# A change to a kernel

A Trainium2 kernel in raw Bass. Each change is traced through the code before it is run; then its result is given, and at the end why.

## The inputs

From the reference program:

~~~python
D_MODEL = 1024
BATCH = 1
SEQ = 1024
DEPTH = 2
CTX_LEN = 256
GRID_W = 64
D_BRANCH = D_MODEL // 2
N_EVEN = (DEPTH + 1) // 2
N_ODD = DEPTH // 2
POOL_WINDOWS = (2, 4, 8, 16)
POOL_GROUP = D_BRANCH // len(POOL_WINDOWS)
SHORT_CONV_W = 3
RWKV_HEAD = 64
RWKV_HEADS = D_BRANCH // RWKV_HEAD
D_DECAY_LORA = 32
D_AAA_LORA = 32
D_GATE_LORA = 96
CONF_CONV_W = 31
EVEN_IN = 6 * D_BRANCH
ODD_IN = 8 * D_BRANCH
NORM_EPS = 1e-6
LNX_EPS = 64e-5
CONF_LN_EPS = 1e-5
_first_inputs = first_inputs
_narrow_inputs = first_inputs
DEPTH_2 = 1
N_ATT_HEADS = 8
ATT_HEAD_DIM = 64
ATT_WIDTH = N_ATT_HEADS * ATT_HEAD_DIM
KV_LATENT = 128
IDX_HEADS = 4
IDX_DIM = 64
TOPK_MAX = 256
Q_BLOCK = 128
N_MLP_GROUPS = 8
MLP_GROUP_DIM = 64
MLP_WIDTH = N_MLP_GROUPS * MLP_GROUP_DIM
CHUNK = 128
MIX_WIDTH = ATT_WIDTH + MLP_WIDTH
D_FF = 2816
DEEPNORM_ALPHA = float((2 * DEPTH_2) ** 0.25)
DEEPNORM_BETA = float((8 * DEPTH_2) ** -0.25)
LN_EPS = 1e-5
_first_inputs_2 = second_inputs
def setup_inputs(seed=0):
    out = dict(first_inputs(seed))
    for name, value in second_inputs(seed + 1).items():
        if name != "x":
            out[name + "_2"] = value
    return out
def setup_inputs(seed=0):
    import zlib
    import numpy as np
    out = dict(_drawn_inputs(seed))
    spreads = {}
    factors = {'kv_norm_g_2': 2.745}
    for name, (base, spread) in spreads.items():
        noise = np.random.default_rng([zlib.crc32(name.encode()), seed]).standard_normal(out[name].shape)
        drawn = base * np.exp(spread * noise) if base else spread * noise
        out[name] = __import__('jax').numpy.asarray(drawn.astype(out[name].dtype))
    for name, factor in factors.items():
        out[name] = (out[name] * factor).astype(out[name].dtype)
    return out
~~~

## The kernel

This version passes the check below. Parts that the changes do not touch are left out, as marked.

~~~python
from contextlib import ExitStack, contextmanager
import itertools
import concourse.bass as bass
import numpy as np
from concourse import mybir
P = 128
D = 1024
KD = D // P
SEQ = 1024
CTX = 256
T = SEQ + CTX
DB = 512
JB = DB // P
# ... lines 14 to 27 left out
HALF = 64
# ... lines 29 to 42 left out
        self.base = 0
class Link:
# ... lines 45 to 51 left out
    def fori(self, n, per):
        self.sem.base += self.here
        self.here = 0
        with self.eng.Fori(0, n) as i:
            self.loop = i * per
            yield i
# ... lines 58 to 63 left out
def program(nc, A):
# ... lines 65 to 79 left out
    S_R, S_K, S_V, S_KK, S_LD0, S_A0, S_LD1, S_A1 = range(8)
    with root:
# ... lines 82 to 131 left out
        class Totals:
            def __init__(self, ctx, name, chunks, squares, groups, acc=None):
                self.chunks, self.squares, self.groups = chunks, squares, groups
                width = max(self.span(gi)[1] for gi in range(len(groups)))
                self.acc = sb(ctx, f"{name}_totals", [P, chunks[-1][0] + chunks[-1][1]]) if acc is None else acc
# ... lines 137 to 218 left out
        def in_turn(n_tiles, prepare, finish, primed=False, following=None):
            if not primed:
                for m in range(2):
                    prepare(m)
            yield
            for m in range(n_tiles):
                if m + 2 < n_tiles:
                    prepare(m + 2)
                finish(m)
                if m + 2 >= n_tiles and following:
                    prepare(m + 2)
                yield
# ... lines 231 to 236 left out
        class Cut:
            def __init__(self, src, parts, kt, chunks):
                self.src, self.parts, self.kt, self.chunks = src, parts, kt, chunks
            def count(self, c, k):
                return c * self.kt + k + 1
            def on_sp(self, sp):
                pass
            def on_pe(self, pe):
                pass
            def on_pool(self, pool):
                pass
            def lead_act(self, act):
                pass
            def lead_dve(self, dve):
                pass
            def await_rows(self, act, c, k):
                pass
# ... lines 254 to 259 left out
            def on_dve(self, dve, cs):
                for c in cs:
                    t, w = self.chunks[c]
                    for k in range(self.kt):
                        dve.wait_ge(high_ready.h, high_ready.base + self.count(c, k))
# ... lines 265 to 269 left out
        class LoadedCut(Cut):
            PIECES = ((0, 2, 0, 512), (2, 4, 0, 512), (4, 8, 0, 512), (0, 4, 512, T), (4, 8, 512, T))
            def on_sp(self, sp):
                for n, (k, end, t, stop) in enumerate(self.PIECES):
# ... lines 274 to 284 left out
        class Norm(Cut):
            def __init__(self, std, name, chunks, eps, centre, gain, bias, in_place, early):
# ... lines 287 to 289 left out
                self.early, self.t_buf, self.ahead = early, None, {}
            def at(self, q):
                return q.base + self.ahead.get(q, 0)
# ... lines 293 to 402 left out
            def on_act(self, act):
                for c, (t, w) in enumerate(self.chunks):
# ... lines 405 to 407 left out
                    for k in range(KD):
                        act.wait_ge(scaled.h, self.at(scaled) + self.count(c, k))
                        high = self.parts.high[:, k, t:t + w]
                        if self.bias is None:
# ... lines 412 to 418 left out
            def low(self, dve, c, k):
                t, w = self.chunks[c]
                dve.wait_ge(high_ready.h, high_ready.base + self.count(c, k))
                low, high = self.parts.low[:, k, t:t + w], self.parts.high[:, k, t:t + w]
                if self.bias is None:
# ... lines 424 to 443 left out
            def early_act(self, act, i, total):
# ... lines 445 to 449 left out
                elif i == 9:
# ... lines 451 to 464 left out
            def on_pool(self, pool):
                if not self.in_place or self.bias is None:
                    return
                for c, (t, w) in enumerate(self.chunks):
                    for k in range(KD):
                        pool.wait_ge(parts_ready.h, parts_ready.base + self.count(c, k))
                        x = xT[:, k, t:t + w]
                        nc.gpsimd.tensor_scalar(x, x, self.bias(k, c), None, ALU.add).then_inc(pool_step.h, 1)
            def await_bias(self, dve, k):
                if self.in_place and self.bias is not None:
                    dve.wait_ge(pool_step.h, pool_step.base + self.count(len(self.chunks) - 1, k))
            def end(self):
# ... lines 477 to 480 left out
                if self.in_place and self.bias is not None:
                    pool_step.base += n * KD
        def combine_stage(name, ring, w_dram, rhs, chunks, groups, update, squares, norm, primed, following, cut=Cut):
            items = [(gi, m) for gi in range(len(groups)) for m in range(KD)]
            n_items = len(items)
            with ExitStack() as ctx:
# ... lines 487 to 490 left out
                with nc.Block(name) as block:
# ... lines 492 to 500 left out
                    def _(act):
# ... lines 502 to 508 left out
                        next(steps)
# ... lines 510 to 515 left out
                    def _(dve):
# ... lines 517 to 530 left out
                        next(steps)
# ... lines 532 to 537 left out
                    def _(pe):
# ... lines 539 to 543 left out
                        for i, (gi, m) in enumerate(items):
# ... lines 545 to 547 left out
                            for c in groups[gi]:
                                t, w = chunks[c]
                                def ready(k):
                                    pe.wait_ge(parts_ready.h, parts_ready.base + head.count(c, k))
# ... lines 552 to 569 left out
        def deepnorm_update(m, t, w, at, alpha=ALPHA):
            x = xT[:, m, t:t + w]
            return nc.vector.scalar_tensor_tensor(x, x, alpha, PS[:, at:at + w], ALU.mult, ALU.add)
        def in_e_stage(ring, parts, head, following):
# ... lines 574 to 598 left out
            with ExitStack() as ctx:
# ... lines 600 to 611 left out
                with nc.Block("in_e") as block:
# ... lines 613 to 639 left out
                    def _(pe):
                        def product(m, c):
# ... lines 642 to 647 left out
                            def ready(k):
                                pe.wait_ge(parts_ready.h, parts_ready.base + head.count(c, k))
# ... lines 650 to 677 left out
                    def _(act):
                        def finish(m):
# ... lines 680 to 687 left out
                            elif q == VB:
# ... lines 689 to 691 left out
                            elif q == GB:
                                act.wait_ge(ya_ready.h, ya_ready.base + 3 * i + 3)
                                act.dma_start(y_out[i], ya).then_inc(ya_stored.h, 16)
                            elif q == ZB:
# ... lines 696 to 699 left out
                        next(steps)
# ... lines 701 to 709 left out
                    def _(dve):
# ... lines 711 to 720 left out
                        def finish(m):
# ... lines 722 to 752 left out
                            elif q == GC:
# ... lines 754 to 767 left out
                            elif q == GB:
# ... lines 769 to 771 left out
                            elif q == ZB:
# ... lines 773 to 785 left out
                        next(steps)
# ... lines 787 to 820 left out
        def mix_stage():
            NH = 2 * JB
            COPIES = 64 + NH
            with ExitStack() as ctx:
# ... lines 825 to 861 left out
                LOUT = (S_LD0, S_LD1, S_A0, S_A1)
                with nc.Block("mix") as block:
# ... lines 864 to 1028 left out
                    def _(pe):
                        def low_rank(j):
                            pe.wait_ge(M["mixed"], 3 * j + 3)
                            for c, (t, w) in enumerate(PAD_CHUNKS):
                                for n in range(2):
                                    lo = HALF * n
                                    last = nc.tensor.matmul(PS[lo:lo + HALF, t:t + w], low1[:, j, lo:lo + HALF],
# ... lines 1036 to 1108 left out
                                if i % 6 == 3:
                                    gate(j, 1)
                                    bonus_sums(j - 1)
                            spread(j)
                        bonus_sums(JB - 1)
            loaded.base += 32
            for q in u_in:
                q.base += 16
            for q in gz_in:
                q.base += 32
            for q in gz_stored + bon_stored:
                q.base += 16 * (JB // 2)
            for q in (bon_part, bon_made, bon_summed, bon_ready):
                q.base += JB
        def scan_stage():
# ... lines 1124 to 1131 stand in the diff
            T_DONE = 2 * 2 + 2 * 4 * (LEVELS - 1)
            X_DONE = 2 * 2 + 2 * 4 * (LEVELS - 2)
            XT_DONE = 2 * 4 * LEVELS
            M_STRICT, M_INCL, M_PAIR_T, M_EYE, M_QUAD, M_LEVELS = range(6)
            T_V, T_A, T_B, T_K = range(4)
            halves = [slice(0, HALF), slice(HALF, P)]
            with ExitStack() as ctx:
                tin = sb(ctx, "scan_tin", [P, 12, JB, P])
                AR = sb(ctx, "AR", [P, 2, 2, JB, NC, 2, HALF])
                Bc = sb(ctx, "Bc", [P, JB, NC, 2, HALF])
                Kc = sb(ctx, "Kc", [P, JB, NC, 2, HALF])
                Vc = sb(ctx, "Vc", [P, JB, NC, 2, HALF])
                cum = sb(ctx, "cum", [P, 2, JB, P])
                cex = sb(ctx, "cex", [P, 2, JB, P])
                E1 = sb(ctx, "E1", [P, 2, JB, P])
# ... lines 1147 to 1164 left out
                names = ("cum_ready", "exp_ready", "prepared", "v_ready", "transposed", "tok_ready", "products", "masked",
# ... lines 1166 to 1169 left out
                scan_stored, scan_in_sem = stored[0], slot_in[0]
                reset_in = slot_in[1]
                ld_in, akk_in, rkv_in = landed[0:2], landed[2], landed[3]
                kab = v("k_a", 0, 4).unsqueeze(2).to_broadcast([P, JB, P])
                units = [(j, h, d) for j in range(JB) for h in range(2) for d in range(2)]
                def own_half(c, d):
                    return c if d == 0 else 1 - c
                def tokens(c, d):
                    return halves[own_half(c, d)]
                def two_banks(b, w=512):
                    return PS[:, b * 512:(b + 2) * 512].rearrange("p (b n) -> p b n", b=2)[:, :, 0:w]
                def unit_at(j, h):
                    return h * JB + j
                def all_turns(body):
                    for g in range(LAST + 1):
                        body(g, g % 2, None if g < CTX_TURNS else g - CTX_TURNS)
                with nc.Block("scan") as block:
                    @block.sync
                    def _(sp):
# ... lines 1189 to 1208 stand in the diff
                        sp.dma_start(masks[:, :, :], A["masks"]).then_inc(loaded.h, 16)
                        load_first(5, S_A0, 1, fwd, akk_in)
                        load_first(3, S_KK, 1, fwd, akk_in)
                        load_first(11, S_A1, 1, bwd, akk_in)
                        load_first(9, S_KK, 1, bwd, akk_in)
                        load_first(0, S_R, 3, fwd, rkv_in)
                        load_first(6, S_R, 3, bwd, rkv_in)
                        sp.wait_ge(S["transposed"], 2)
                        load_turn(CTX_AT + P, CTX_AT)
                        for n in range(MAIN_TURNS):
                            turn = CTX_TURNS + n - 1
                            sp.wait_ge(S["transposed"], 8 * turn + 2)
                            load_turn(n * P, SEQ - P - n * P, 8 * turn + 2, turn * PRODUCTS)
                    @block.vector
# ... lines 1223 to 1237 stand in the diff
                                at0, at1 = plog[:, p, 0, d], plog[:, p, 1, d]
                                wide = lambda x: x.unsqueeze(3).to_broadcast([P, JB, NC, HALF])
                                link(nc.vector.tensor_tensor_scan(
                                    c.rearrange("p j t -> p (j t)"), reset[:, :, :].rearrange("p j t -> p (j t)"),
                                    decay.rearrange("p j t -> p (j t)"), 0.0, ALU.mult, ALU.add))
                                yield
# ... lines 1244 to 1249 stand in the diff
                                    link(nc.vector.tensor_copy(at1, q4(ce)[:, :, :, 32:33].squeeze(3)))
                                    link(nc.vector.tensor_tensor(at0, q4(c)[:, :, :, 63:64].squeeze(3), at1,
                                                                 ALU.subtract))
                                    yield
                                    link(nc.vector.tensor_tensor(q4(c), wide(at1), q4(ce), ALU.subtract))
                                f_in = fold[:, p, :, d]
                                first, second = d, 1 - d
                                link(nc.vector.tensor_tensor(f_in[:, 0], plog[:, 1 - p, 1, d, :, second],
                                                             at0[:, :, first], ALU.add))
# ... lines 1259 to 1265 stand in the diff
                                f = lambda q: tin[:, 6 * d + q]
                                part = Kc[:, :].rearrange("p j c d t -> p (j c d t)")[:, d * 512:d * 512 + 512]\
                                    .rearrange("p (j t) -> p j t", j=JB)
                                link(nc.vector.scalar_tensor_tensor(part, f(aa), -1.0, kab, ALU.add, ALU.mult))
                                nc.vector.tensor_tensor(f(aa), f(kk), f(aa), ALU.mult)
                                yield
                                if g == 0:
                                    dve.wait_ge(rkv_in.h, rkv_in.base + 32)
                                link(nc.vector.scalar_tensor_tensor(f(k_), part, 1.0, f(k_), ALU.add, ALU.mult))
                                yield
                            for d in range(2):
                                dve.wait_ge(S["exp_ready"], g * 2 + (d + 1))
                                for c in ((slice(0, NC),), (1, 0))[d]:
                                    q = c if d == 0 else 1 - c
                                    f = lambda x: x.rearrange("p j (q t) -> p j q t", q=NC)[:, :, q]
                                    nc.vector.tensor_tensor(Kc[:, :, c, d], f(tin[:, 6 * d + k_]), f(cum[:, d]),
                                                            ALU.mult)
                                    nc.vector.tensor_tensor(Bc[:, :, c, d], f(tin[:, 6 * d + aa]), f(cum[:, d]),
                                                            ALU.mult)
                                    yield
                                    nc.vector.scalar_tensor_tensor(AR[:, p, 0, :, c, d], f(tin[:, 6 * d + kk]), -1.0,
                                                                   f(E1[:, d]), ALU.mult, ALU.mult)
                                    last = nc.vector.tensor_tensor(AR[:, p, 1, :, c, d], f(tin[:, 6 * d + r]),
# ... lines 1289 to 1299 stand in the diff
                            def decayed(dst, c, b):
                                strict_incl = masks[:, M_STRICT:M_INCL + 1].rearrange("p q t -> p (q t)")
                                return nc.vector.copy_predicated(
                                    dst[:, c], strict_incl.unsqueeze(1).to_broadcast([P, 2 * JB, P]).bitcast(mybir.dt.int32),
                                    PS[:, b * 512:(b + 2) * 512].rearrange("p (u t) -> p u t", t=P))
                            def pairs_turned(c, b):
                                src = PS[:, b * 512:(b + 2) * 512].rearrange("p (u t) -> p u t", t=HALF)
                                return nc.vector.copy_predicated(
                                    XT0[:, c], masks[:, M_PAIR_T].unsqueeze(1).to_broadcast([P, 2 * JB, HALF])
                                    .bitcast(mybir.dt.int32), src[:, 0::2])
                            def pairs(c):
                                return nc.vector.transpose(X0[:, c].rearrange("p u t -> p (u t)"),
                                                           XT0[:, c].rearrange("p u t -> p (u t)"))
                            for c in range(NC):
                                dve.wait_ge(S["products"], g * PRODUCTS + 4 * (c + 1))
                                decayed(LMB, c, 4 * c)
# ... lines 1316 to 1318 left out
                            for lv in range(1, LEVELS + 1):
                                for c in range(NC):
                                    dve.wait_ge(S["t_done"], g * T_DONE + (2 + 2 * c if lv == 1 else
                                                                           4 + 8 * (lv - 2) + 4 * c + 4))
                                    if lv == 1:
                                        m = masks[:, M_QUAD].unsqueeze(1).to_broadcast([P, 2 * JB, HALF])
                                        ins = nc.vector.tensor_tensor(
                                            TT[:, c], bank(2 + 2 * c).rearrange("p (u t) -> p u t", t=HALF), m,
                                            ALU.mult)
                                    else:
                                        at = M_LEVELS + 2 * (lv - 2)
                                        m = masks[:, at:at + 2].unsqueeze(2).to_broadcast([P, 2, JB, HALF])
                                        by_head = lambda x: x.rearrange("p h (j t) -> p h j t", j=JB)
                                        ins = nc.vector.tensor_tensor(
                                            TT[:, c].rearrange("p (h j) t -> p h j t", h=2),
                                            by_head(two_banks(2 + 2 * c, 256)), m, ALU.mult)
                                    ins.then_inc(S["t_ready"], 1)
# ... lines 1336 to 1341 stand in the diff
                                pass
                            for c in range(NC):
                                dve.wait_ge(S["uv_ready"], g * NC + (c + 1))
                                dve.wait_ge(S["sa_done"], g * (4 * NC) + (4 * c + 4))
                                nc.vector.tensor_tensor(SA[:, c].rearrange("p (h u) t -> p h (u t)", h=2),
                                                        two_banks(0, 256),
                                                        UV[:, c].rearrange("p (h u) t -> p h (u t)", h=2),
# ... lines 1349 to 1354 stand in the diff
                                                             st.rearrange("p d j v -> p d (j v)"), two_banks(2, 256),
                                                             ALU.add))
# ... lines 1357 to 1362 stand in the diff
                    def _(act):
                        link = Link(act, act_step)
                        def exponentials(g, p, d):
                            act.wait_ge(S["cum_ready"], g * 2 + (d + 1))
                            link(nc.scalar.activation(E1[:, d], cex[:, d], ACT.Exp, scale=-EXP_HALF))
                            yield
                            link(nc.scalar.activation(cex[:, d], cum[:, d], ACT.Exp, scale=-EXP_HALF))
                            yield
                            nc.scalar.activation(cum[:, d], cum[:, d], ACT.Exp, scale=EXP_HALF)
                            yield
                            nc.scalar.activation(fold[:, p, :, d], fold[:, p, :, d], ACT.Exp, scale=-EXP_HALF)\
                                .then_inc(S["exp_ready"], 1)
                        def copy_turned(g, p, lo, hi):
                            for n in range(lo, hi):
                                act.wait_ge(S["transposed"], g * 8 + (n + 1))
                                nc.scalar.activation(tok[:, p, n // 2, n % 2].rearrange("p j k -> p (j k)"), bank(6 + n % 2),
# ... lines 1379 to 1388 left out
                        for d in range(2):
                            for _ in exponentials(0, 0, d):
                                pass
# ... lines 1392 to 1394 left out
                        def body(g, p, out):
                            last = g == LAST
                            exps = [iter(()) if last else exponentials(g + 1, 1 - p, d) for d in range(2)]
# ... lines 1398 to 1401 left out
                            def keep_turned(lo, hi):
                                if not last:
                                    copy_turned(g + 1, 1 - p, lo, hi)
                            for lv in range(1, LEVELS + 1):
                                for c in range(NC):
                                    by_head = lambda x: x[:, c].rearrange("p (h j) t -> p h (j t)", h=2)
                                    xt_n = g * XT_DONE + (8 * (lv - 1) + 4 * c + 4)
                                    if lv == 1:
                                        move(flat(X, c), bank(2 + 2 * c), "x_done", g * X_DONE + (2 + 2 * c), "x_ready")
                                        act.wait_ge(S["xt_done"], xt_n)
                                        nc.scalar.activation(by_head(XT)[:, 0], bank(6 + c, 256), ACT.Copy)
                                        nc.scalar.activation(by_head(XT)[:, 1], bank(3 + 2 * c, 256), ACT.Copy)\
                                            .then_inc(S["xt_ready"], 1)
                                    elif lv < LEVELS:
                                        move(by_head(X), two_banks(2 + 2 * c, 256), "x_done",
                                             g * X_DONE + (4 + 8 * (lv - 2) + 4 * c + 4), "x_ready")
                                        move(flat(XT, c), bank(6 + c), "xt_done", xt_n, "xt_ready")
                                    else:
# ... lines 1420 to 1429 stand in the diff
                                move(WT[:, c].rearrange("p d j t -> p d (j t)"), two_banks(2 + 2 * c, 256), "wt_done",
                                     g * (4 * NC) + (4 * c + 4), "wt_ready")
                                move(flat(UV, c), bank(6 + c), "uv_done", g * (2 * NC) + (2 * c + 2), "uv_ready")
                            if out:
                                act.wait_ge(scan_stored.h, out * 32 + scan_stored.base)
                            for c in range(NC):
                                keep_turned(4 * c, 4 * c + 2)
                                if out is not None:
                                    act.wait_ge(S["o_done"], out * (4 * NC) + (4 * c + 4))
                                    for d in range(2):
                                        nc.scalar.activation(osb[:, d, :, tokens(c, d)],
                                                             bank(4 + d, 256, c * 256).rearrange("p (j t) -> p j t", j=JB),
                                                             ACT.Copy).then_inc(o_ready.h, 1)
                                keep_turned(4 * c + 2, 4 * c + 4)
                            if out is None:
# ... lines 1445 to 1453 left out
                    def _(pool):
                        def join_values(g):
                            if g:
                                pool.wait_ge(scan_in_sem.h, g * LOADS + scan_in_sem.base)
# ... lines 1458 to 1466 left out
                        def body(g, p, out):
                            if g != LAST:
# ... lines 1469 to 1471 left out
                    def _(pe):
                        def turn_over(g, p, lo, hi):
                            if lo == 0:
# ... lines 1475 to 1477 left out
                            for n in range(lo, hi):
# ... lines 1479 to 1487 left out
                        def body(g, p, out):
                            last_turn = g == LAST
# ... lines 1490 to 1504 left out
                            def spread(place, src, lhsT, rhs_, done):
                                for j, h, d in units:
                                    u, at = unit_at(j, h), halves[src(h, d)]
                                    b, n, to = place(h, d)
                                    ins = nc.tensor.matmul(bank(b, HALF, (n + j) * HALF)[halves[to]], lhsT[at, u],
# ... lines 1510 to 1514 left out
                            def t_products(lv, c):
                                if lv == 1:
# ... lines 1517 to 1519 left out
                                if lv == 2:
                                    pe.wait_ge(S["xt_ready"], g * (2 * LEVELS) + (c + 1))
                                pe.wait_ge(S["x_ready"], g * (2 * (LEVELS - 1)) + (2 * (lv - 2) + c + 1))
                                spread(lambda h, d: (2 + 2 * c + h, 0, d ^ h), same, LMB[:, c, :, 0:HALF], X[:, c], "t_done")
                            def x_products(lv, c):
                                if lv == 1:
# ... lines 1526 to 1528 left out
                                else:
                                    pe.wait_ge(S["xt_ready"], g * (2 * LEVELS) + (2 * (lv - 2) + c + 1))
                                pe.wait_ge(S["t_ready"], g * (2 * LEVELS) + (2 * (lv - 1) + c + 1))
                                if lv == 1:
# ... lines 1533 to 1535 left out
                                elif lv < LEVELS:
# ... lines 1537 to 1540 left out
                            decayed_products(0, Bc, 0, "products")
                            if out is not None:
                                pe.wait_ge(o_ready.h, o_ready.base + out * 4)
                            decayed_products(1, Bc, 4, "products")
                            pe.wait_ge(S["masked"], g * MASKED + 1)
                            decayed_products(0, Kc, 0, "products")
# ... lines 1547 to 1552 left out
                            decayed_products(1, Kc, 0, "products")
                            x_products(1, 1)
                            for lv in range(2, LEVELS + 1):
                                for c in range(NC):
                                    t_products(lv, c)
                                if lv == 2:
# ... lines 1559 to 1563 left out
                                for c in range(NC):
                                    x_products(lv, c)
# ... lines 1566 to 1579 left out
                            for c in range(NC):
# ... lines 1581 to 1595 left out
                                if out is not None:
# ... lines 1597 to 1611 left out
                                pe.wait_ge(S["sa_ready"], g * NC + (c + 1))
                                if not end:
                                    across(2, lambda j, h, d: tok[halves[d], p, T_B, c, j, halves[h]],
                                           lambda j, h, d: SA[halves[d], c, unit_at(j, h)], "u_done", True, start=False)
                                if out is not None:
                                    pe.wait_ge(S["r_done"], out * (2 * NC) + (2 * c + 2))
                                    across(o_bank, lambda j, h, d: tok[halves[d], p, T_V, c, j, halves[h]],
                                           lambda j, h, d: LMK[halves[d], c, unit_at(j, h), HALF:P], None, False,
                                           start=False, stop=False, at=c * 256)
                                    across(o_bank, lambda j, h, d: SA[halves[d], c, unit_at(j, h)],
                                           lambda j, h, d: LMB[halves[d], c, unit_at(j, h), HALF:P], "o_done", True,
                                           start=False, at=c * 256)
                                if not last_turn:
                                    turn_over(g + 1, 1 - p, 4 * c + 2, 4 * c + 4)
                        all_turns(body)
# ... lines 1627 to 1633 stand in the diff
            pool_step.base += 4
            stored[0].base += 32 * MAIN_TURNS
            o_ready.base += 4 * MAIN_TURNS
        def rwkv_out_stage(yT, ring, following):
            OF, OB, BON, GZ = range(4)
            NH = 2 * JB
            turns = [(c, j) for c in range(2) for j in range(JB)]
            row_in, side_in = landed, slot_in
            rows_added, rows_centred, rows_kept, heads_summed = norm_done, mean_done, sq_done, sum_done
            heads_spread, rows_scaled = cen_done, y_ready
            with ExitStack() as ctx:
                tin = sb(ctx, "ro_tin", [P, JB, 4, SEQ])
                o = sb(ctx, "ro_o", [P, JB, SEQ])
                sq = sb(ctx, "ro_sq", [P, 2, SEQ])
                rstd = sb(ctx, "ro_rstd", [NH, SEQ])
# ... lines 1649 to 1758 left out
        def in_o_stage(ring, parts, head):
# ... lines 1760 to 1777 left out
            with ExitStack() as ctx:
# ... lines 1779 to 1786 left out
                with nc.Block("in_o") as block:
# ... lines 1788 to 1797 left out
                    def _(pe):
                        def product(m, c):
# ... lines 1800 to 1805 left out
                            def ready(k):
                                pe.wait_ge(parts_ready.h, parts_ready.base + head.count(c, k))
# ... lines 1808 to 1831 left out
                    def _(act):
                        def finish(m):
# ... lines 1834 to 1871 left out
                            elif kind == "silu":
# ... lines 1873 to 1875 left out
                        next(steps)
# ... lines 1877 to 1899 left out
                    def _(dve):
                        def taps():
                            for j in range(JB):
                                nc.vector.tensor_scalar(cv[:, j, :], h[:, j, :], v("conf_dw_w", 4 * HALF_TAPS + j),
                                                        v("conf_dw_b", j), ALU.mult, ALU.add).then_inc(conv_done.h, 1)
                                yield
                                done = 1
                                for tap in range(TAPS):
# ... lines 1908 to 1917 left out
                                    yield
# ... lines 1919 to 1928 left out
                        def finish(m):
# ... lines 1930 to 1939 left out
                            elif kind == "out":
# ... lines 1941 to 1947 left out
                        next(steps)
                        head.on_dve(dve)
                        taken = 0
                        for m, _ in enumerate(steps):
                            ready = TAPS * (min(m + 1, 2 * JB) // 2)
                            for _ in range(min(TAPS_A_TILE, ready - taken)):
                                next(conv)
# ... lines 1955 to 1994 left out
        def ffn_stage(name, ring, w_up, w_down, head, norm, is_last, following):
# ... lines 1996 to 2013 left out
            biased_in = head.bias is not None
# ... lines 2015 to 2040 left out
            with ExitStack() as ctx:
# ... lines 2042 to 2051 left out
                norm.ahead = head.counts()
# ... lines 2053 to 2063 left out
                def await_slot(eng, q, w):
# ... lines 2065 to 2068 left out
                    elif j >= 7:
                        eng.wait_ge(prod.h, prod.base + 4 + (j - 7) // 2 + 1)
                    elif j >= 3:
# ... lines 2072 to 2080 left out
                def row(part, o, i):
                    return (hh if part is xh else hl)[:, i] if o is None else part[:, o, i]
# ... lines 2083 to 2112 left out
                with nc.Block(name) as block:
                    @block.sync
                    def _(sp):
# ... lines 2116 to 2141 left out
                        if is_last:
                            for c, (t, w) in enumerate(MAIN_CHUNKS):
                                for k in range(1, KD, 2):
                                    sp.wait_ge(biased_rows.h, biased_rows.base + (KD if biased_in else 0) + norm.count(c, k))
# ... lines 2146 to 2168 left out
                    def _(pe):
# ... lines 2170 to 2185 left out
                        def product(q, i):
# ... lines 2187 to 2193 left out
                            elif i < 4 and q == N_PLAIN:
# ... lines 2195 to 2241 left out
                        for i in range(2 * KD):
# ... lines 2243 to 2247 left out
                            elif i >= 3:
# ... lines 2249 to 2260 left out
                    def _(act):
                        def x_part(o, i, n):
                            high, bias = row(xh, o, i), row_bias(o, i)
                            if bias is None:
# ... lines 2265 to 2294 left out
                        for k in range(KD):
                            act.wait_ge(scaled.h, head.at(scaled) + head.count(0, k))
# ... lines 2297 to 2303 left out
                        for k in range(KD):
                            act.wait_ge(scaled.h, head.at(scaled) + head.count(1, k))
# ... lines 2306 to 2359 left out
                        def biased(c):
                            t, w = MAIN_CHUNKS[c]
                            for k in range(KD):
                                act.wait_ge(scaled.h, norm.at(scaled) + norm.count(c, k))
# ... lines 2364 to 2379 left out
                    def _(dve):
                        def x_rest(o, i, n):
                            dve.wait_ge(x_high.h, x_high.base + n + 1)
                            high, low, bias = row(xh, o, i), row(xl, o, i), row_bias(o, i)
                            if bias is None:
# ... lines 2385 to 2459 left out
                        dve.wait_ge(scaled.h, head.at(scaled) + head.count(1, KD - 1))
# ... lines 2461 to 2481 left out
                        for q in QUADS:
                            m = 0
                            for i in range(7):
# ... lines 2485 to 2491 left out
                                elif i == 3:
# ... lines 2493 to 2497 left out
                                elif i == 4:
# ... lines 2499 to 2502 left out
                                elif i == 5:
# ... lines 2504 to 2507 left out
                                elif i == 6:
# ... lines 2509 to 2546 left out
                norm.ahead = {}
# ... lines 2548 to 2562 left out
        def mixer_stage(mT, ring, head, following):
            NQ, NH = SEQ // P, 8
# ... lines 2565 to 2590 left out
            with ExitStack() as mixer:
# ... lines 2592 to 2635 left out
                def take(steps, us):
                    while us > 0:
                        cost = next(steps, None)
                        if cost is None:
                            return
                        us -= cost
                with ExitStack() as ctx:
# ... lines 2643 to 2665 left out
                    with nc.Block("in_2") as block:
# ... lines 2667 to 2688 left out
                        def _(pe):
                            def product(m, c):
# ... lines 2691 to 2696 left out
                                def ready(k):
                                    pe.wait_ge(parts_ready.h, parts_ready.base + head.count(c, k))
# ... lines 2699 to 2701 left out
                            def unit(u):
# ... lines 2703 to 2705 left out
                                elif u == 3:
# ... lines 2707 to 2711 left out
                            def sums(banks, x, count, ready, need, done):
                                for c, (t, w) in enumerate(MAIN_CHUNKS):
                                    pe.wait_ge(ready, need(c))
                                    for j in range(count):
                                        last = nc.tensor.matmul(bank(banks[c]), avg[:, :], x(j, t, w), start=j == 0,
                                                                stop=j == count - 1)
# ... lines 2718 to 2775 left out
                        def _(act):
# ... lines 2777 to 2807 left out
                            next(steps)
# ... lines 2809 to 2841 left out
                        def _(dve):
# ... lines 2843 to 2869 left out
                            next(steps)
# ... lines 2871 to 2967 left out
                def steps_of(n):
                    for k in range(0, n // NH + 1, 4):
                        yield place["head", n, k], k, min(4, n // NH + 1 - k)
                with nc.Block("attention") as block:
# ... lines 2972 to 3065 left out
                    def _(act):
# ... lines 3067 to 3073 left out
                        def turned(n):
# ... lines 3075 to 3077 left out
                            for k0 in range(0, n // NH + 1, 4):
                                t, count = place["head", n, k0], min(4, n // NH + 1 - k0)
                                act.wait_ge(S["a_transposed"], t + 1)
                                nc.scalar.activation(pT[:, p % 2, k0:k0 + count, n % 2, :],
                                                     bank(4 + t % 2, count * P).rearrange("p (k t) -> p k t", k=count),
# ... lines 3083 to 3120 left out
                    def _(dve):
# ... lines 3122 to 3124 left out
                        def select(b):
# ... lines 3126 to 3129 left out
                            if b in SIGNED:
# ... lines 3131 to 3133 left out
                                yield 0.6 + 1.04e-3 * w
                                link(nc.vector.tensor_scalar(e, x, thr, 3.0e38, ALU.is_le, ALU.mult))
                                yield 0.1 + 0.67e-3 * w
# ... lines 3137 to 3144 left out
                                yield 0.9 + 1.04e-3 * w
# ... lines 3146 to 3148 left out
                            yield 0.6 + 1.04e-3 * w
                            link(nc.vector.tensor_scalar(e, x, thr, None, ALU.is_equal))
                            yield 0.1 + 0.67e-3 * w
                            link(nc.vector.tensor_tensor_scan(o, one_row[:, 0:w], e, 0.0, ALU.mult, ALU.add))
                            yield 0.2 + 2.1e-3 * w
                            link(nc.vector.scalar_tensor_tensor(o, o, spare[:, 1:2], e, ALU.is_gt, ALU.mult))
                            yield 0.25 + 1.04e-3 * w
                            link(nc.vector.scalar_tensor_tensor(x, x, thr, o, ALU.is_lt, ALU.max))
                            yield 0.25 + 1.04e-3 * w
                            link(nc.vector.tensor_scalar(x, x, -NEG, None, ALU.mult))
                            selected.add(b)
                            yield 0.1 + 0.67e-3 * w
                        fill = itertools.chain(*[select(b) for b in groups[0]])
# ... lines 3162 to 3187 left out
                        take(fill, 13.0)
                        dve.wait_ge(S["a_loaded"], 32)
                        for s in range(STEPS + 1):
                            b = s // 4
                            if s < PAIRS:
                                while b >= 2 and b not in selected:
                                    if b >= 5:
                                        finish_round()
                                    next(fill if b < 5 else late)
                                for n in (2 * s, 2 * s + 1):
                                    add(n)
                                    if n < len(ROUNDS_AT):
                                        take(fill, 0.4 * (b + 1))
# ... lines 3201 to 3204 left out
                                    else:
                                        finish_round()
                                        take(itertools.chain(fill, late), 0.65 * (b + 1))
# ... lines 3208 to 3219 left out
        def setup_stage(ring, norm, first_tiles):
            LOADS_AT = (0, 2, 6, 11, 16)
            N_FIRST = LOADS_AT[-1]
            with ExitStack() as ctx:
# ... lines 3224 to 3229 left out
                with nc.Block("setup") as block:
                    @block.sync
                    def _(sp):
                        sp.dma_start(cs[:, :, :], A["c_rows"].to_broadcast([P, 2, D])).then_inc(loaded.h, 16)
                        for n, (lo, hi) in enumerate(zip(LOADS_AT, LOADS_AT[1:])):
                            sp.dma_start(ada[:, lo:hi], A["ada"][lo:hi].rearrange("n p k -> p n k")).then_inc(landed[n].h, 16)
# ... lines 3236 to 3331 left out
def constants():
    i = np.arange(P)
    same_head = (i[:, None] // 64 == i[None, :] // 64)
    before = (i[:, None] < i[None, :])
# ... lines 3336 to 3340 left out
    for at in (0, 32, 64):
# ... lines 3342 to 3347 left out
    lower = [((row >> lv) % 2 == 1) & ((col >> lv) == (row >> lv) - 1) for lv in range(N_LEVELS)]
# ... lines 3349 to 3353 left out
    for w in POOL_WINDOWS:
        for length in (LINE, CTX):
            t = np.arange(length)
            lo, hi = np.clip(t - w // 2, 0, length), np.clip(t - w // 2 + w, 0, length)
            counts.append(1.0 / (hi - lo))
# ... lines 3359 to 3365 left out
def kernel(**inputs):
    import concourse.bacc as bacc
    from concourse.bass_utils import run_bass_kernel_spmd
    g = {k: np.asarray(a) for k, a in inputs.items()}
    def tiles(w, order=None):
        k, n = w.shape
        t = w.reshape(k // P, P, n // P, P).transpose(2, 1, 0, 3)
        return t if order is None else t[order]
# ... lines 3374 to 3413 left out
~~~

## The check

Each version is built for the chip and then run in the instruction-level simulator with its race detector on. The run must end, and the outputs must be finite and agree with the reference within bounds. A version can fail by a data race, a semaphore race, a deadlock, NaN or inf, wrong values, a read of memory that it has not written, or a refusal by the build. The simulator fills memory that was never written with NaN and refuses most reads of bytes that still belong to an earlier tile.

## Change 1, to the kernel above

~~~diff
--- before.py
+++ after.py
@@ -1124,8 +1124,8 @@
             NC = P // HALF
             MASKED = 6
             PRODUCTS = 16
-            LOADS = 16 * 8
-            PIECE_AT = (2, 6, 10, 12)
+            LOADS = 16 * 6
+            PIECE_AT = (2, 6, 10)
             CTX_TURNS, MAIN_TURNS = CTX // P, SEQ // P
             LAST = CTX_TURNS + MAIN_TURNS - 1
             LEVELS = N_LEVELS - 1
@@ -1189,20 +1189,19 @@
                         sp.dma_start(reset[:, :, :], A["reset"]).then_inc(reset_in.h, 16)
                         flat_in = scan_in[:].rearrange("a j p t -> p (a j) t")
                         to = tin[:, :].rearrange("p f j t -> p (f j) t")
-                        PIECES = ((2, 1, 2, 0), (8, 1, 2, 1), (0, 2, 0, 0), (3, 1, 3, 0), (4, 2, 4, 0), (6, 2, 0, 1),
-                                  (9, 1, 3, 1), (10, 2, 6, 1))
-                        def load_turn(fwd, bwd, transposed=None, products=None):
-                            for n, (lo, count, at, d) in enumerate(PIECES):
-                                if n and transposed and n < 4:
-                                    sp.wait_ge(S["transposed"], transposed + 2 * n)
-                                elif n and products is not None:
-                                    sp.wait_ge(S["products"], products + PIECE_AT[n - 4])
-                                t = (fwd, bwd)[d]
-                                sp.dma_start(to[:, lo * JB:(lo + count) * JB, :],
-                                             flat_in[:, at * JB:(at + count) * JB, t:t + P]).then_inc(scan_in_sem.h, 16)
                         def load_first(lo, at, n, t, q):
                             sp.dma_start(to[:, lo * JB:(lo + n) * JB, :], flat_in[:, at * JB:(at + n) * JB, t:t + P])\
                                 .then_inc(q.h, 16)
+                        PIECES = ((2, 2, 2, 0), (8, 2, 2, 1), (5, 1, 5, 0), (0, 2, 0, 0), (6, 2, 0, 1), (11, 1, 7, 1))
+                        def load_turn(fwd, bwd, transposed=None, products=None):
+                            for d, (lo, at, t) in enumerate(((4, S_LD0, fwd), (10, S_LD1, bwd))):
+                                load_first(lo, at, 1, t, ld_in[d])
+                            for n, (lo, count, at, d) in enumerate(PIECES):
+                                if transposed and n < 3:
+                                    sp.wait_ge(S["transposed"], transposed + 2 * n + 2)
+                                elif products is not None:
+                                    sp.wait_ge(S["products"], products + PIECE_AT[n - 3])
+                                load_first(lo, at, count, (fwd, bwd)[d], scan_in_sem)
                         fwd, bwd = CTX_AT, CTX_AT + P
                         load_first(4, S_LD0, 1, fwd, ld_in[0])
                         load_first(10, S_LD1, 1, bwd, ld_in[1])
@@ -1223,15 +1222,12 @@
                     def _(dve):
                         link = Link(dve, dve_step)
                         r, k_, vv, kk, ld, aa = range(6)
-                        def prepare(g, p):
-                            if g:
-                                dve.wait_ge(scan_in_sem.h, g * LOADS + scan_in_sem.base)
-                            else:
+                        def decays(g, p, ds):
+                            if g == 0:
                                 dve.wait_ge(reset_in.h, reset_in.base + 16)
                                 dve.wait_ge(pool_step.h, pool_step.base + 1)
-                            for d in range(2):
-                                if g == 0:
-                                    dve.wait_ge(ld_in[d].h, ld_in[d].base + 16)
+                            for d in ds:
+                                dve.wait_ge(ld_in[d].h, ld_in[d].base + 16 * (g + 1))
                                 c, ce = cum[:, d], cex[:, d]
                                 decay = tin[:, 6 * d + ld]
                                 q4 = lambda x: x.rearrange("p j (q t) -> p j q t", q=NC)
@@ -1244,6 +1240,7 @@
                                 if d == 0:
                                     link(nc.vector.tensor_copy(at0, q4(c)[:, :, :, 31:32].squeeze(3)))
                                     link(nc.vector.tensor_tensor(q4(c), q4(c), wide(at0), ALU.subtract))
+                                    yield
                                     link(nc.vector.tensor_copy(at1, q4(c)[:, :, :, 63:64].squeeze(3)))
                                 else:
                                     link(nc.vector.tensor_tensor(ce, c, decay, ALU.subtract))
@@ -1259,7 +1256,10 @@
                                 link(nc.vector.tensor_tensor(f_in[:, 1], at1[:, :, first], at0[:, :, second], ALU.add))
                                 nc.vector.tensor_tensor(ce, c, decay, ALU.subtract).then_inc(S["cum_ready"], 1)
                                 yield
-                            if g == 0:
+                        def operands(g, p):
+                            if g:
+                                dve.wait_ge(scan_in_sem.h, g * LOADS + scan_in_sem.base)
+                            else:
                                 dve.wait_ge(pool_step.h, pool_step.base + 4)
                                 dve.wait_ge(akk_in.h, akk_in.base + 64)
                             for d in range(2):
@@ -1289,11 +1289,15 @@
                                                                    f(cex[:, d]), ALU.mult)
                                 last.then_inc(S["prepared"], 1)
                                 yield
+                        def prepare(g, p):
+                            yield from decays(g, p, (1,) if g > 1 else (0, 1))
+                            yield from operands(g, p)
                         for _ in prepare(0, 0):
                             pass
                         def body(g, p, out):
                             last = g == LAST
                             steps = iter(()) if last else prepare(g + 1, 1 - p)
+                            ahead = decays(g + 2, p, (0,)) if g + 2 <= LAST else iter(())
                             def fill(n):
                                 for _ in range(n):
                                     next(steps, None)
@@ -1336,6 +1340,8 @@
                                     if lv == 1:
                                         dve.wait_ge(S["products"], g * PRODUCTS + 4 * (NC + c + 1))
                                         decayed(LMK, c, 0).then_inc(S["masked"], 1)
+                                        if c == NC - 1 and g:
+                                            fill(2)
                                     else:
                                         fill(2)
                             for _ in steps:
@@ -1349,6 +1355,9 @@
                                                         ALU.add).then_inc(S["sa_ready"], 1)
                                 if last and c == NC - 1:
                                     return
+                                if c == NC - 1:
+                                    next(ahead, None)
+                                    next(ahead, None)
                                 dve.wait_ge(S["u_done"], g * (4 * NC) + (4 * c + 4))
                                 st = ST[:, :, :, :]
                                 link(nc.vector.tensor_tensor(st.rearrange("p d j v -> p d (j v)"),
@@ -1357,6 +1366,8 @@
                                 factor = fold[:, p, 1] if c == 0 else fold[:, 1 - p, 0]
                                 nc.vector.tensor_tensor(st, st, factor.unsqueeze(3).to_broadcast([P, 2, JB, HALF]),
                                                         ALU.mult).then_inc(S["st_ready"], 1)
+                            for _ in ahead:
+                                pass
                         all_turns(body)
                         link.end()
                     @block.scalar
@@ -1420,10 +1431,10 @@
                                         move(by_head(XT), two_banks(2 + 2 * c, 256), "xt_done", xt_n, "xt_ready")
                                     if lv == 2:
                                         move(flat(AKV, c), bank(c), "akv_done", g * (2 * NC) + (2 * c + 2), "akv_ready")
-                                    if lv in (3, 4):
+                                    if lv in (2, 3):
                                         for _ in range(2):
-                                            next(exps[lv - 3], None)
-                                for e in exps[0:max(lv - 2, 0)]:
+                                            next(exps[lv - 2], None)
+                                for e in exps[0:max(lv - 1, 0)]:
                                     for _ in e:
                                         pass
                             for c in range(NC):
@@ -1627,7 +1638,7 @@
             loaded.base += 16
             reset_in.base += 16
             for q in ld_in:
-                q.base += 16
+                q.base += 16 * (LAST + 1)
             akk_in.base += 64
             rkv_in.base += 32
             slot_in[0].base += LOADS * LAST
~~~

### Trace

1. The diff, in order:
   - LOADS goes 128 to 96 and PIECE_AT loses an entry.
   - SP: six `PIECES` on `scan_in_sem`. `tin` rows 4 and 10 (ld) go first each turn, on `ld_in[0]` and `ld_in[1]`.
   - DVE: `prepare` is split into `decays(g,p,ds)` and `operands(g,p)`. d=0 gains a yield. `ahead = decays(g+2,p,(0,))` is added.
   - DVE: `fill(2)` is added at lv 1, c=1, when g>0. Two `next(ahead)` run at c=1 before `u_done`, and the rest is drained at the end of the body.
   - ACT: exponentials move from lv 3/4 to lv 2/3.
   - The end base of `ld_in` becomes 16*(LAST+1).

2. Piece coverage. (2,2,2,0) fills rows 2,3 from S_V, S_KK. (8,2,2,1) fills 8,9 from the same. (5,1,5,0) takes S_A0=5. (0,2,0,0) and (6,2,0,1) take r,k. (11,1,7,1) takes S_A1=7. The ld loads fill row 4 from S_LD0=4 and row 10 from S_LD1=6. All 12 rows are written once. The pieces give 6*16=96=LOADS. `PIECE_AT[n - 3]` uses indices 0 to 2. `load_turn` is called only after `load_first` is defined.

3. Counts. CTX_TURNS=2, MAIN_TURNS=8, LAST=9. `ld_in[d]` gets 16 at turn 0 and 16 for each of turns 1 to 9, 160 in all. The waits are 16*(g+1), and the base adds 160. `scan_in_sem` gets 96*9=LOADS*LAST. Both sums match.

4. Can a semaphore mix two loads in flight? The ld load of turn G follows `transposed` 8*(G-1)+2. If that implies prepared(G-1), then `decays(G-1)` has already seen the full earlier count. The lines in `turn_over` under `lo == 0` are left out. The unchanged first call gives evidence: `load_turn(CTX_AT + P, CTX_AT)` overwrites every `tin` row behind `transposed` >= 2 alone, while operands(0) reads eight of those rows. The passing race-checked version therefore needs transposed 2 to imply prepared(0). The wait is written for a general g as far as shown. On this basis the ld rows, and kk at 8*turn+4 (earlier than before), are free when overwritten.

5. Which turn does each decay belong to? prepare(0) and prepare(1) take d 0,1, since `g > 1` is false. Body 0's ahead makes turn 2, d=0, and body 1's prepare(2) takes d=1. Body 7's ahead makes turn 9, and body 8 has none. `cum_ready` runs 1,2,3,4, then 5 (turn 2 d0), 6 (turn 2 d1), 7, and so on. It matches ACT's g*2+(d+1).

6. Does ahead overwrite `cum[:,0]`/`cex[:,0]` while they are needed? They hold turn g+1 values. Their readers are exponentials(g+1,0), seen through `exp_ready`, and operands(g+1), drained by `for _ in steps` before the SA loop. The same-engine gap matters because the Trainium skill's Bass page says that same-engine waits are often required. Between operands and ahead's scan lies c=0's `link(...)` on ST. `Link`'s call body is left out, but its use on dependent chains shows that it waits for its own instruction.

7. Is `fold[:,p,:,0]` overwritten too soon? Body g reads `fold[:, p, 1]` at c=0 and `fold[:, 1 - p, 0]` at c=1. The two early `next(ahead)` cover the scan, then at0 and the subtraction. The third, with `f_in`, runs after the loop, and by then the c=0 multiply has been followed by linked ops. The c=1 multiply reads buffer 1-p, which is disjoint. The overwritten `plog[:,p,:,0]` was last read by decays(g+1), d=0, and ahead's own read `plog[:, 1 - p, 1, 0]` is turn g+1's, as wanted.

8. Can ahead's wait hang? Body g waits `ld_in[0]` >= 16*(g+3). SP must pass products g*16+10 for the previous turn's pieces, which PE reached at the start of body g, then transposed 8*(g+1)+2. PE makes the latter by its (0,2) turn-over of g+1. The printed (4c+2,4c+4) call leaves that one at or before c=0, before the `sa_ready` wait. It needs prepared(g+1), already drained. DVE has already released SA c=1 before waiting. No cycle forms.

9. ACT at lv 2, g=0, waits `cum_ready` >= 3 after c=0's moves. DVE has no lv-1 fill here. Its nexts at lv 2 c=0 are 1,2 and at c=1 are 3,4; next 3 raises `cum_ready`. DVE reaches c=1 on t_done from t_products(2,1), which needs only x_ready 2 and xt_ready 2, from ACT's lv 1. PE issues both t_products before x_products. So ACT is released. A d=0 decay takes three nexts, the added yield included, and that still fits.

10. ACT at lv 3, c=0, g=0, waits `cum_ready` 4, which is next 6. DVE's lv 3 c=0 fill gives 5,6 after its TT increment. t_done there needs x_ready for lv 2 c=0, made before ACT's exponentials. For a middle turn (g=4), d=0 was counted at the end of body 3, and d=1 is next 3, made at lv 2 c=0. Both come early enough.

11. Do operands wait on ACT too soon? g=4: nexts 1,2 at lv 1; 3,4 and 5,6 at lv 2; 7,8 at lv 3 c=0. Next 8 waits exp_ready for d=0, which ACT drains at the end of lv 2. DVE must not have withheld anything ACT's lv 2 needs: both lv-2 t_ready increments precede it. Next 10 waits for d=1 and falls at lv 3 c=1 after that level's second t_ready, so ACT can finish lv 3 and drain `exps[1]`. Closed.

12. operands(g+1) writes `part` into Kc at next 4. The previous readers are decayed_products(g). DVE waited for products g*16+16 at lv 1 c=1, before any fill. `scan_in_sem` for g+1 depends only on transposed 8g+8 and products 16g+10, both already passed. AR goes to buffer 1-p, which PE left in body g-1.

13. E1[:,0], now written at lv 2, had operands(g) as its reader. cum_ready for g+1 comes later on DVE behind linked ops, so that order holds. The last body returns at c=1 with empty iterators. No operand shape or engine is new.

14. Weighing: no fault is found. The riskiest access is the ahead scan and fold write for turn g+2 during body g, closed by the drained `steps`, the c=0 link and the late third next. The remaining risk is the unprinted `prepared` wait behind `transposed`, inferred from the unchanged first load. The forecast is that this version passes.

Verdict before the run: it passes the check (chance of passing: 88 in 100).

### Result

The version passed the check. It also gave the right result on a Trainium2 chip.

## Why change 1 passed

A near version deadlocked:

~~~text
DeadlockException: Deadlock detected!
simulate(): machine quiescent with 72 timeline(s) still parked — deadlock:
  core 0 I-10723: parked on SemWait { wait: SyncWait { sync_type: semaphore, id: 192, ant_name: Some("t_ready"), wait_mode: sem_ge_imm, wait_value: Some(16), wait_reg: None }, receive_overhead_ns: 29 }
  core 0 I-7432: parked on SemWait { wait: SyncWait { sync_type: semaphore, id: 187, ant_name: Some("transposed"), wait_mode: sem_ge_imm, wait_value: Some(18), wait_reg: None }, receive_overhead_ns: 0 }
[cut]
~~~

From that version to this one:

~~~diff
--- before.py
+++ after.py
@@ -1432,8 +1432,8 @@
                                     if lv == 2:
                                         move(flat(AKV, c), bank(c), "akv_done", g * (2 * NC) + (2 * c + 2), "akv_ready")
-                                    if lv in (3, 4):
+                                    if lv in (2, 3):
                                         for _ in range(2):
-                                            next(exps[lv - 3], None)
-                                for e in exps[0:max(lv - 2, 0)]:
+                                            next(exps[lv - 2], None)
+                                for e in exps[0:max(lv - 1, 0)]:
                                     for _ in e:
                                         pass
~~~

The tight place is DVE's `fill(2)` after each `t_ready` increment from lv 2 on, which can run into `operands` and wait on `exp_ready`. The message shows `t_ready` parked at 16. `N_LEVELS` is not printed, but with LEVELS = 5 (likely), PE's `g * (2 * LEVELS) + (2 * (lv - 1) + c + 1)` gives 16 at g=1, lv 3, c=1.

In body 1, two nexts run at lv 1, four at lv 2, and 7 and 8 at lv 3, c=0. Three nexts are the d=1 decays, four the first half of `operands`. Next 8 therefore waits `exp_ready` for turn 2, d=0, before DVE issues `t_ready` 16. In the near version ACT runs only two of the four d=0 exponentials at lv 3, c=0. The fourth, which increments `exp_ready`, follows the lv 3, c=1 moves, which need `x_products(3, 1)` and so `t_ready` 16: a cycle. The `transposed` wait for 18 is likely SP downstream.

Here `if lv in (2, 3)` with `exps[0:max(lv - 1, 0)]` drains d=0 by the end of lv 2. The d=1 set ends at lv 3, c=1, and next 10, which waits for it, comes after that level's second `t_ready`. The rule comes from the code: a wait inside a fill must not depend on an increment DVE issues later.

The trace in hindsight. The forecast was right. Step 11 decided it: it counted next 8 at lv 3, c=0 and next 10 at lv 3, c=1 against ACT's drains, the very cycle of the near version, though it took g=4 where the near version likely stopped at g=1. Steps 9 and 10 closed the opposite direction, ACT waiting on `cum_ready`.



Steps 4, 6 and 8 rested on left-out lines: the `prepared` wait in `turn_over`, the call body of `Link`, and the place of PE's first `turn_over` call. The pass shows no race and no hang there in the simulator. The chip run gave the right result, but does not by itself prove each of those orders.

To carry over. When filler work on one engine gains steps or starts earlier, recount at which level each step's semaphore wait falls, and check that the engine raising that semaphore can do so without an increment the filling engine issues after that fill.
